# A change to a kernel

A Trainium2 kernel in raw Bass. Each change is traced through the code before it is run; then its result is given, and at the end why.

## The inputs

From the reference program:

~~~python
D_MODEL = 1024
BATCH = 1
SEQ = 1024
DEPTH = 1
DEC_BATCH = 8
DEC_SEQ = 8
PAST_LEN = 4096
PAGE_SIZE = 128
D_MIX = D_MODEL
D_ATTN = D_MIX // 2
D_CONV = D_MIX - D_ATTN
HEAD_DIM = 64
N_HEADS = D_ATTN // HEAD_DIM
N_IDX_HEADS = 8
IDX_DIM = 32
TOPK_MAX = 256
CONV_WIDTH = 3
D_FF = 4 * D_MODEL
N_BUCKETS = 32
MAX_DISTANCE = 128
Q_BLOCK = 128
EPS = 1e-6
ATTN_SCALE = HEAD_DIM ** -0.5
INDEX_SCALE = (IDX_DIM ** -0.5) * (N_IDX_HEADS ** -0.5)
SPLITS = (D_ATTN, D_ATTN, D_ATTN,
          N_IDX_HEADS * IDX_DIM, IDX_DIM,
          N_IDX_HEADS,
          D_CONV, D_CONV, D_CONV)
D_IN = sum(SPLITS)
kernel_name = "hymba_dsa_shortconv_decode_step"
_drawn_inputs = setup_inputs
def setup_inputs(seed: int = 0) -> dict:
    key = jax.random.key(seed)
    ks = jax.random.split(key, 20)
    n_pages = PAST_LEN // PAGE_SIZE
    in_use = DEC_BATCH * n_pages
    n_phys = in_use + max(1, in_use // 4)
    f32 = jnp.float32
    nrm = lambda k, shape, s=1.0: (jax.random.normal(k, shape, f32) * s)
    page_table = jax.random.permutation(ks[0], n_phys)[:in_use].reshape(DEC_BATCH, n_pages).astype(jnp.int32)
    return {
        "x_prompt": nrm(ks[1], (BATCH, SEQ, D_MODEL)),
        "x_sample": nrm(ks[2], (DEC_BATCH, DEC_SEQ, D_MODEL)),
        "cache_k": nrm(ks[3], (DEPTH, n_phys, PAGE_SIZE, N_HEADS, HEAD_DIM)),
        "cache_v": nrm(ks[4], (DEPTH, n_phys, PAGE_SIZE, N_HEADS, HEAD_DIM)),
        "cache_kidx": nrm(ks[5], (DEPTH, n_phys, PAGE_SIZE, IDX_DIM)),
        "state_conv": nrm(ks[6], (DEPTH, DEC_BATCH, CONV_WIDTH - 1, D_CONV)),
        "page_table": page_table,
        "rel_bias": nrm(ks[7], (N_BUCKETS, N_HEADS), 0.5),
        "g_mix": 1.0 + nrm(ks[8], (DEPTH, D_MODEL), 0.01),
        "w_in": nrm(ks[9], (DEPTH, D_MODEL, D_IN), D_MODEL ** -0.5),
        "conv_w": nrm(ks[10], (DEPTH, CONV_WIDTH, D_CONV), CONV_WIDTH ** -0.5),
        "w_out": nrm(ks[11], (DEPTH, D_MIX, D_MODEL), D_MIX ** -0.5),
        "g_mlp": 1.0 + nrm(ks[12], (DEPTH, D_MODEL), 0.01),
        "w_up": nrm(ks[13], (DEPTH, D_MODEL, D_FF), D_MODEL ** -0.5),
        "w_down": nrm(ks[14], (DEPTH, D_FF, D_MODEL), D_FF ** -0.5),
        "g_final": 1.0 + nrm(ks[15], (D_MODEL,), 0.01),
    }
def setup_inputs(seed=0):
    import zlib
    import numpy as np
    out = dict(_drawn_inputs(seed))
    spreads = {}
    factors = {}
    for name, (base, spread) in spreads.items():
        noise = np.random.default_rng([zlib.crc32(name.encode()), seed]).standard_normal(out[name].shape)
        drawn = base * np.exp(spread * noise) if base else spread * noise
        out[name] = __import__('jax').numpy.asarray(drawn.astype(out[name].dtype))
    for name, factor in factors.items():
        out[name] = (out[name] * factor).astype(out[name].dtype)
    return out
~~~

## The kernel

This version passes the check below. Parts that the changes do not touch are left out, as marked.

~~~python
from contextlib import ExitStack
import numpy as np
import concourse.bass as bass
from concourse import mybir
from concourse.alu_op_type import AluOpType as ALU
ACT = mybir.ActivationFunctionType
F32 = mybir.dt.float32
I32 = mybir.dt.int32
BF16 = mybir.dt.bfloat16
U16 = mybir.dt.uint16
U8 = mybir.dt.uint8
AX = mybir.AxisListType.X
ds = bass.ds
P = 128
D = 1024
KT = D // P
SEQ = 1024
NB = SEQ // P
DB, DS = 8, 8
SMP = DB * DS
TOK = SEQ + SMP
PAST, PAGE = 4096, 128
NPG = PAST // PAGE
NPAIR = NPG // 2
H, HD = 8, 64
IH, ID = 8, 32
DA = H * HD
# ... lines 28 to 30 left out
NBUCK, MAXDIST = 32, 128
# ... lines 32 to 34 left out
NEG = -1e30
LOW = -3.4028234663852886e38
TILES = [(t * P, min(P, TOK - t * P)) for t in range((TOK + P - 1) // P)]
NT = len(TILES)
CH = [(0, 384), (384, 384), (768, TOK - 768)]
CW = 384
# ... lines 41 to 47 left out
SEGW = [(i + 1) * P for i in range(FIRST, NB)]
NEWC = 2 * NPG * P // 4
SEGW.append(NEWC + SMP)
NSEG = len(SEGW)
SEGO = [sum(SEGW[:s]) for s in range(NSEG)]
SMPSEG = NSEG - 1
SCW = sum(SEGW)
# ... lines 55 to 62 stand in the diff
    c = np.zeros((P, KW), np.float32)
    c[:, K_ID:K_ID + P] = np.eye(P)
    c[:, K_ONE:K_ONE + P] = 1.0
    c[:, K_PAIR:K_PAIR + P] = (r[:, None] % 64) == (r[None, :] % 64)
    q = np.arange(SMP)
    own = (q[:, None] // DS == q[None, :] // DS) & (q[None, :] <= q[:, None])
# ... lines 69 to 74 stand in the diff
        nf = np.maximum(n, 1).astype(np.float32)
        large = half + (np.log(nf / np.float32(half)) / np.float32(math.log(MAXDIST / half))
# ... lines 77 to 82 left out
    ohs = np.zeros((NBUCK, 3, DS, P), np.float32)
# ... lines 84 to 96 left out
    sel = np.zeros((P, DB, P), np.float32)
    for b in range(DB):
        sel[r, b, (r // 64) * 64 + b * 8 + r % 8] = 1.0
# ... lines 100 to 106 stand in the diff
    UNITS.append(("idx", t, "act"))
    if t:
# ... lines 109 to 125 left out
for k, x, e in UNITS:
    _n[e] += 1
    UCNT.append(_n[e])
NPB = 6
# ... lines 130 to 140 stand in the diff
    ctx = ExitStack()
    with ctx:
        def sem(name):
            return ctx.enter_context(nc.semaphore(name))
        arena = ctx.enter_context(nc.sbuf_tensor("arena", [P, 53200], F32))
        psum = ctx.enter_context(nc.psum_tensor("psum", [P, 8, 512], F32))
# ... lines 147 to 149 left out
        def place(n, at=None):
            if at is None:
                at = top[0]
                top[0] += n
            return arena[:, at:at + n], at
        def v3(ap, **k):
            return ap.rearrange("p (a b) -> p a b", **k)
        xT_, XAT = place(KT * TOK)
        xT = v3(xT_, a=KT)
        nT_, NTAT = place(KT * TOK)
        nT = v3(nT_, a=KT)
        mixT_, MIXAT = place(KT * TOK)
        mixT = v3(mixT_, a=KT)
        const, _ = place(KW)
        ident = const[:, K_ID:K_ID + P]
        ones = const[:, K_ONE:K_ONE + P]
        pairsum = const[:, K_PAIR:K_PAIR + P]
        colsT, _ = place(NROWS)
# ... lines 168 to 174 stand in the diff
        kiw = v3(kiw_, a=NT)
# ... lines 176 to 182 stand in the diff
        pgidx_, _ = place(2)
        pgidx = pgidx_.bitcast(I32)
        small, _ = place(64)
# ... lines 186 to 191 left out
        ptb_, _ = place(DB * NPG)
        ptb = ptb_.bitcast(I32)
        mm = small[:, 48:50]
        gm = small[:, 50:51]
        nmx = small[:, 52:56]
        rs8_, _ = place(16)
        rs8 = v3(rs8_, a=2)
        rinv8, _ = place(8)
        ulast_, _ = place(4 * 18)
        ulast = v3(ulast_, a=4)
        kT_, KTAT = place(4 * (TOK + 64))
        kT = v3(kT_, a=4)
        V_, VAT = place(NT * DA)
        V = v3(V_, a=NT)
        QIAT = top[0]
        qiT_, _ = place(2 * TOK)
        qiT = v3(qiT_, a=2)
        kiT4, _ = place(TOK)
        krow_, KRAT = place(2 * 512)
        krow = v3(krow_, a=2)
        kirep_, _ = place(2 * P, KRAT + 512)
        kirep = v3(kirep_, a=2)
        W0 = top[0]
        slab, _ = place(2 * KT * 512)
        slab = slab.rearrange("p (s k c) -> p s k c", s=2, k=KT)
        uw = 2 + SEQ + DB * (2 + DS)
        ubuf, _ = place(uw)
# ... lines 219 to 221 left out
        xrow = [arena[:, MIXAT + 1024 * t:MIXAT + 1024 * (t + 1)] for t in range(8)] + [V_[:, 0:1024]]
        prow = krow_[0:NROWS, 0:P]
# ... lines 224 to 229 stand in the diff
        QiBD_, _ = place(2048, KTAT)
        QiBD = QiBD_.rearrange("p (b k h q) -> p b k h q", b=DB, k=4, h=IH)
        WB_, _ = place(1024, KTAT + 2048)
        WB = v3(WB_, a=DB)
        SEL_, _ = place(1024, KTAT + 3072)
        SEL = v3(SEL_, a=DB)
        wcol, _ = place(8, KTAT + 4096)
        relu_ = krow_
        relu = v3(relu_, a=2)
        urow_, _ = place(512, KRAT)
        SC, SCAT = place(SCW, XAT)
        seg = [SC[:, o:o + w] for o, w in zip(SEGO, SEGW)]
        junk = arena[:, XAT + SCW:XAT + SCW + 1584].bitcast(U8)
        eqb = arena[:, XAT + SCW + 1584:XAT + SCW + 2096].bitcast(BF16)
# ... lines 244 to 255 stand in the diff
        probT = pT_.rearrange("p (s k q) -> p s k q", s=2, k=NB)
        mnear_, _ = place(2048, W0 + 4096)
        mnear = mnear_.rearrange("p (h c) -> p h c", h=H)
        nbias_, _ = place(2048, W0 + 6144)
        nbias = nbias_.rearrange("p (h c) -> p h c", h=H)
        arow, _ = place(512, KRAT)
        rings = [place(4096, NTAT + 4096 * k)[0].rearrange("p (s k d) -> p s k d", s=4, k=2) for k in range(2)]
# ... lines 263 to 278 stand in the diff
        wdn = v3(arena[:, W0 + 4096:W0 + 8192], a=4)
        assert 8192 <= 4608 + 8 * DA
        hT_, _ = place(4 * TOK, MIXAT)
        hT = v3(hT_, a=4)
        yrow = [arena[:, MIXAT + 1024 * s:MIXAT + 1024 * (s + 1)] for s in range(2)]
        def bank(b):
            return psum[:, b, :]
        const_in, rows_in, ptab_in, pgidx_in = sem("const_in"), sem("rows_in"), sem("ptab_in"), sem("pgidx_in")
        rb_in, ohp_in, ohs_in, rows_turned = sem("rb_in"), sem("ohp_in"), sem("ohs_in"), sem("rows_turned")
        cols_ready, eps_set, x_turned, xt_dve = sem("cols_ready"), sem("eps_set"), sem("x_turned"), sem("xt_dve")
        xt_act, sq_ready, sq_used, root_ready = sem("xt_act"), sem("sq_ready"), sem("sq_used"), sem("root_ready")
        norm_ready, pj_ready, pj_act, pj_dve = sem("norm_ready"), sem("pj_ready"), sem("pj_act"), sem("pj_dve")
        kirep_ready, conv_done, v_ready, v_act = sem("kirep_ready"), sem("conv_done"), sem("v_ready"), sem("v_act")
        vst, kist, ust, dve_step = sem("vst"), sem("kist"), sem("ust"), sem("dve_step")
        act_step, wi_ready, wi_out, wi_in = sem("act_step"), sem("wi_ready"), sem("wi_out"), sem("wi_in")
        sel_in, ulast_ready, ulast_turned, urow_ready = sem("sel_in"), sem("ulast_ready"), sem("ulast_turned"), sem("urow_ready")
        ix_ready, ix_relu, ix_acc, causal_done = sem("ix_ready"), sem("ix_relu"), sem("ix_acc"), sem("causal_done")
# ... lines 296 to 311 stand in the diff
        y_turned, up_relu, yr_act, yr_dve = sem("y_turned"), sem("up_relu"), sem("yr_act"), sem("yr_dve")
        x_in = [sem(f"x_in{t}") for t in range(NT)]
        x2_in = [sem(f"x2_in{t}") for t in range(NT)]
        slab_in = [sem(f"slab_in{n}") for n in range(8)]
        kring_in = [sem(f"kring_in{s}") for s in range(4)]
        vring_in = [sem(f"vring_in{s}") for s in range(4)]
        kst = [sem("k_stored0"), sem("k_stored1")]
        yst = [sem("y_stored0"), sem("y_stored1")]
# ... lines 320 to 351 left out
        def _(sp):
# ... lines 353 to 385 left out
            sp.dma_start(btab, btsb[0:H, :].rearrange("h (o c) -> h o c", o=1).broadcast_to([H, P, 383])).then_inc(bt_out, 16)
            sp.wait_ge(wi_ready, 1)
            sp.dma_start(wscr, wis[0:SMP, NT - 1, :]).then_inc(wi_out, 16)
            sp.wait_ge(bs_done, 1)
            sp.dma_start(SEL_, a["c_sel"]).then_inc(sel_in, 16)
            sp.wait_ge(wi_out, 16)
            for k in range(2):
                for h in range(IH):
                    sp.dma_start(wcol[k * 64 + h * 8:k * 64 + h * 8 + 8, :],
                                 wscr[:, h].rearrange("(b q) -> q b", b=DB), allow_slow_non_contiguous=True).then_inc(wi_in, 16)
            sp.wait_ge(pj_ready, NFIRST)
            load_slab(2)
            sp.wait_ge(v_ready, NT)
# ... lines 399 to 402 left out
                sp.wait_ge(pj_ready, UPOS[LAST_OF_SLAB[n - 2]] + 1)
                load_slab(n)
# ... lines 405 to 410 stand in the diff
                    ptb[0:1, ds(i * 8, 8)], engines=[mybir.EngineType.SP], min_val=0, max_val=src.shape[0] - 1,
                    skip_runtime_bounds_check_because="the page table holds indices of physical pages")
                for s in range(4):
                    sp.wait_ge(used, i * 4 + s + 1)
                    for g in range(2):
                        sp.dma_start(ring[64 * g:64 * g + 64, s, :, :],
                                     src[ds(ids[2 * s + g], 1), :, :].rearrange("o r (k d) -> (o r) k d", k=2)).then_inc(ring_in[s], 16)
            with sp.Fori(0, VLAG // 2) as i:
                pages(i, ck, kring, kring_in, k_used)
            with sp.Fori(VLAG // 2, LGN // 2) as i:
                pages(i, ck, kring, kring_in, k_used)
                pages(i - VLAG // 2, cv, vring, vring_in, v_used)
            with sp.Fori(LGN // 2, NSTEP // 2) as i:
                pages(i - VLAG // 2, cv, vring, vring_in, v_used)
            sp.wait_ge(pv_done, LGN)
            sp.wait_ge(qk_ready, NTILE)
            for t in range(NT):
                sp.dma_start(xrow2[t][0:TILES[t][1], :], rows_of(xp, xs, t)).then_inc(x2_in[t], 16)
            sp.dma_start(wout, w_out_v).then_inc(wout_in, 16)
            sp.wait_ge(x2_turned, 2 * NT)
# ... lines 431 to 442 left out
        def _(pool):
# ... lines 444 to 447 left out
            pool.wait_ge(x_turned, 2 * NT)
# ... lines 449 to 483 left out
        def _(act):
# ... lines 485 to 543 left out
            for n in range(NIX):
# ... lines 545 to 549 left out
                if n % 6 == 5:
# ... lines 551 to 554 left out
                    act.activation(V[0:TILES[t][1], t, :], bank(6 + t % 2)[0:TILES[t][1], :], ACT.Copy).then_inc(v_act, 1)
            for half in range(2):
                for g in range(0, 8, 2):
# ... lines 558 to 560 left out
                    act.activation(kiTc[:, 4 * g:4 * g + 4, :], bank(6).rearrange("p (a b) -> p a b", a=4), ACT.Copy).then_inc(kc_act, 1)
# ... lines 562 to 568 left out
            act.wait_ge(act_step, 4)
# ... lines 570 to 582 stand in the diff
                    w = (i + 1) * P
                    act.wait_ge(lg_max, n + 1)
# ... lines 585 to 590 stand in the diff
                    if m >= 2:
# ... lines 592 to 598 stand in the diff
                               ACT.Copy).then_inc(x2_act, 1)
            act.wait_ge(wo_done, 3 * KT)
# ... lines 601 to 619 left out
        def _(pe):
# ... lines 621 to 628 left out
            pe.sem_inc(dn_ready, 1)
            pe.sem_inc(k_used, 4)
            pe.sem_inc(v_used, 4)
# ... lines 632 to 642 left out
            pe.wait_ge(xt_dve, NT)
            pe.wait_ge(xt_act, NT)
            pe.transpose(bank(7)[:, 0:NROWS], prow, ident[0:NROWS, 0:NROWS]).then_inc(rows_turned, 1)
            pe.wait_ge(rbd_ready, 1)
# ... lines 647 to 656 stand in the diff
                kind, x, e = UNITS[u]
# ... lines 658 to 732 left out
            for half in range(2):
# ... lines 734 to 744 left out
                def sums(n):
                    pe.wait_ge(si_relu, n + 1)
                    pe.matmul(bank(n % 4), WB[:, n // 4, :], relu[:, n % 2, :], start=(n < 4), stop=(n >= 28),
                              skip_group_check=True).then_inc(si_sum, 1)
# ... lines 749 to 761 left out
            for ch in range(4):
                i = pe.transpose(bank(6)[0:18, ch * P:(ch + 1) * P], ulast[:, ch, :], ident)
# ... lines 764 to 778 stand in the diff
                s = m % 4
                pe.wait_ge(kring_in[s], 32 * (m // 4 + 1))
                for kk in range(2):
                    if m:
                        pe.wait_ge((kt_act, kt_dve)[kk], m)
# ... lines 784 to 823 stand in the diff
                w = (i_ + 1) * P
# ... lines 825 to 832 left out
            def turn(n, g):
# ... lines 834 to 837 left out
                if bank2[0]:
                    pe.wait_ge(*bank2[0])
# ... lines 840 to 843 left out
            def values(n):
# ... lines 845 to 850 left out
                for k in range(i_ + 1):
                    i = pe.matmul(bank(3)[:, h * HD:(h + 1) * HD], probT[:, n % 2, k, :], V[:, k, h * HD:(h + 1) * HD],
# ... lines 853 to 860 stand in the diff
                    values(n - 2)
                if n < LGN:
# ... lines 863 to 896 stand in the diff
                    pe.wait_ge(*bank2[0])
# ... lines 898 to 901 left out
            pe.wait_ge(*bank2[0])
            pe.wait_ge(*bank6[0])
# ... lines 904 to 911 stand in the diff
                        i = pe.transpose(bank((2 * t + g) % 8)[:, k * P:k * P + w], xrow2[t][0:w, (4 * g + k) * P:(4 * g + k + 1) * P],
                                         ident[0:w, 0:w])
                    i.then_inc(x2_turned, 1)
            pe.wait_ge(x2_dve, NT)
            pe.wait_ge(x2_act, NT)
# ... lines 917 to 925 left out
            pe.wait_ge(wo_done, 3 * KT)
# ... lines 927 to 961 left out
        def _(dve):
            steps = [0, 0]
            def link(ins):
                ins.then_inc(dve_step, 1)
                steps[1] += 1
                dve.wait_ge(dve_step, steps[0] + steps[1])
# ... lines 968 to 975 left out
            dve.sem_inc(y_done, 1)
# ... lines 977 to 983 left out
            dve.wait_ge(rb_in, 32)
# ... lines 985 to 994 stand in the diff
                w = TILES[t][1]
# ... lines 996 to 998 left out
                dve.tensor_copy(kirep[0:w, t % 2, :].rearrange("p (a b) -> p a b", a=4),
                                kiw[0:w, t:t + 1, 0:ID].broadcast_to([w, 4, ID])).then_inc(kirep_ready, 1)
# ... lines 1001 to 1086 left out
            dve.tensor_tensor(WB, SEL, wcol.rearrange("p (b o) -> p b o", o=1).broadcast_to([P, DB, P]), ALU.mult).then_inc(wb_ready, 1)
# ... lines 1088 to 1093 left out
            dve.wait_ge(si_sum, 32)
            for q in range(4):
# ... lines 1096 to 1102 stand in the diff
            dc, dn = cnt[:, SMPSEG:NSEG], SMPSEG
            def both_halves():
# ... lines 1105 to 1137 left out
            smp = seg[SMPSEG]
# ... lines 1139 to 1151 left out
            link(dve.scalar_tensor_tensor(out=smp, in0=smp, scalar=thr[:, SMPSEG:NSEG], in1=TZ, op0=ALU.is_gt, op1=ALU.add))
            for pair in range(2):
# ... lines 1154 to 1160 stand in the diff
                e, cu = eqb[:, 0:w], cum[:, 0:w]
                link(dve.tensor_scalar(e, seg[s], th, None, ALU.is_equal))
# ... lines 1163 to 1165 left out
                dve.tensor_scalar(seg[s], seg[s], NEG, None, ALU.mult).then_inc(sel_done, 1)
# ... lines 1167 to 1171 left out
            conv_out(3)
            dve.wait_ge(ulast_turned, 1)
# ... lines 1174 to 1193 stand in the diff
                dve.wait_ge(lg_ready, n + 1)
# ... lines 1195 to 1206 left out
                if far:
                    m = seg[i_ - FIRST][:, 0:far]
                    dve.tensor_tensor_reduce(pr[:, 0:far], v[:, 0:far], m, 1.0, LOW, ALU.add, ALU.max, mm[:, 0:1]).then_inc(dve_step, 1)
# ... lines 1210 to 1222 left out
            def block_row(i_):
# ... lines 1224 to 1228 left out
                dve.tensor_tensor(arow.rearrange("p (h d) -> p h d", h=H), bank(3).rearrange("p (h d) -> p h d", h=H),
                                  rinv8.rearrange("p (h o) -> p h o", o=1).broadcast_to([P, H, HD]), ALU.mult).then_inc(arow_ready, 1)
            def block_cols(i_):
                dve.wait_ge(arow_turned, i_ + 1)
                dve.tensor_copy(mixT[:, 0:4, i_ * P:(i_ + 1) * P], bank(2).rearrange("p (a b) -> p a b", a=4)).then_inc(blk_done, 1)
# ... lines 1234 to 1302 stand in the diff
                    block_cols(STEP_TURN[n])
            for t, (o, w) in enumerate(TILES):
                dve.wait_ge(x2_turned, 2 * t + 1)
                dve.tensor_copy(xT[:, 0:4, o:o + w], bank((2 * t) % 8).rearrange("p (a b) -> p a b", a=4)[:, :, 0:w]).then_inc(x2_dve, 1)
            for u in range(3 * KT):
# ... lines 1308 to 1310 left out
                dve.tensor_tensor(xT[:, j, o:o + w], bank(u % 6)[:, 0:w], xT[:, j, o:o + w], ALU.add).then_inc(wo_done, 1)
            rms(1)
            with dve.Fori(0, 8) as g:
                for u in range(24):
# ... lines 1315 to 1317 left out
                    dve.tensor_tensor(xT[:, j, o:o + w], bank(u % 6)[:, 0:w], xT[:, j, o:o + w], ALU.add).then_inc(y_done, 1)
# ... lines 1319 to 1342 left out
~~~

## The check

Each version is built for the chip and then run in the instruction-level simulator with its race detector on. The run must end, and the outputs must be finite and agree with the reference within bounds. A version can fail by a data race, a semaphore race, a deadlock, NaN or inf, wrong values, a read of memory that it has not written, or a refusal by the build. The simulator fills memory that was never written with NaN and refuses most reads of bytes that still belong to an earlier tile. The race detector takes semaphore waits and drains, with what follows from them, as order. Queue order serves between TensorE's matmuls and transposes, except in the row-tile case below; on another engine it does not order a compute instruction's write after an earlier compute instruction's read, whatever the distance. It also counts as data races, when nothing orders them, two engines on one PSUM bank and 32-partition quadrant, reads included; two matmuls from different row tiles of one tiling mode into one bank and quadrant; and two Pool instructions in which different Q7 cores both read or both write the same 16 partitions, the cores being counted from each operand's start partition. A wait on an engine's compute instruction covers its earlier compute instructions. Most reads of SBUF or PSUM bytes last written under another tensor's name are refused, padding included.

## Change 1, to the kernel above

~~~diff
--- before.py
+++ after.py
@@ -55,8 +55,8 @@
 TIEBITS = 13
 R_GMIX, R_GMLP, R_GFIN, R_CW, R_ST = 0, KT, 2 * KT, 3 * KT, 3 * KT + 3 * (DC // P)
 NROWS = R_ST + DB * 2 * (DC // P)
-K_ID, K_ONE, K_PAIR, K_M01, K_NF, K_CAUS = 0, 128, 256, 384, 448, 512
-KW = 768
+K_ID, K_ONE, K_PAIR, K_M01, K_NF, K_CAUS, K_SQ = 0, 128, 256, 384, 448, 512, 768
+KW = 776
 def build_constants():
     import math
     r = np.arange(P)
@@ -69,6 +69,13 @@
     c[:SMP, K_M01:K_M01 + SMP] = own
     c[:SMP, K_NF:K_NF + SMP] = np.where(own, 0.0, LOW)
     c[:, K_CAUS + P:K_CAUS + 2 * P] = np.where(r[None, :] <= r[:, None], 0.0, NEG)
+    c[:SMP, K_SQ:K_SQ + DS] = (q[:, None] % DS) == np.arange(DS)[None, :]
+    one = np.uint16(0x3F80)
+    seld = np.zeros((P, DB, P), np.uint16)
+    for b in range(DB):
+        mine = (r[:, None] // 64 == r[None, :] // 64) & (r[:, None] % 64 // 8 == b) & (r[:, None] % 8 == r[None, :] % 8)
+        seld[:, b, :] = mine * one
+    own_head = ((q[:, None] // DS) == (np.arange(DA)[None, :] // HD)) * one
     def bucket(dist):
         n = np.maximum(dist, 0)
         half = NBUCK // 2
@@ -100,7 +107,7 @@
     ints = np.zeros((P, 64), np.int32)
     ints[:, :31] = 1 << (30 - np.arange(31))
     return {"c_main": c, "c_ohp": ohp, "c_ohs": ohs.reshape(NBUCK, -1), "c_rank": rank.astype(np.uint16),
-            "c_sel": sel.reshape(P, -1), "c_ints": ints,
+            "c_sel": sel.reshape(P, -1), "c_seld": seld.reshape(P, -1), "c_bd": own_head.astype(np.uint16), "c_ints": ints,
             "c_tie": np.broadcast_to(2.0 ** (TIEBITS - 1 - np.arange(16, dtype=np.float32)), (P, 16)).copy()}
 UNITS = []
 for t in range(NT):
@@ -130,11 +137,15 @@
 LAST_OF_SLAB = {2: ("k", NT - 1), 3: ("q", (3, 2)), 4: ("bg", (0, 2)), 5: ("bg", (1, 2))}
 VLAG = 10
 LGN = NB * H
-NSTEP = LGN + VLAG
+NSTEP = LGN + VLAG + 1
 NTILE = DB * NPAIR
 STEP_MAX = {H * (b + 1): b for b in range(DB)}
 STEP_SUM = {H * (b + 1) + 2: b for b in range(DB)}
-STEP_OUT = {H * (b + 2) + 1: b for b in range(DB)}
+STEP_OUT = {H * (b + 1) + VLAG: b for b in range(DB)}
+QKN, _q = [], 0
+for _s in range(NSTEP):
+    _q += _s < LGN or _s in STEP_OUT
+    QKN.append(_q)
 STEP_ROW = {H * (i + 1) + 1: i for i in range(NB)}
 STEP_TURN = {H * (i + 1) + 2: i for i in range(NB)}
 def build(nc, a, outs):
@@ -168,7 +179,7 @@
         ints_, _ = place(64)
         ints = ints_.bitcast(I32)
         tieb, _ = place(16)
-        sq_, _ = place(2 * CW)
+        sq_, SQAT = place(2 * CW)
         sq = v3(sq_, a=2)
         root, _ = place(CW)
         kiw_, _ = place(NT * NIDX)
@@ -176,7 +187,6 @@
         wis_, _ = place(NT * IH)
         wis = v3(wis_, a=NT)
         bS_, _ = place(192)
-        bS = bS_.rearrange("p (t q h) -> p t q h", t=3, q=DS)
         rbd, _ = place(8)
         rb31, _ = place(8)
         cnt2, _ = place(8)
@@ -224,6 +234,8 @@
         ohp, _ = place(383, VAT + 1024)
         btsb, _ = place(383, VAT + 1408)
         ohs, _ = place(3072, KTAT)
+        RQ_, _ = place(512, KTAT + 3072)
+        RQ = RQ_.rearrange("p (q h r) -> p q h r", q=DS, h=H)
         kx, _ = place(4096, MIXAT)
         kiTc_, _ = place(4096, MIXAT + 4096)
         kiTc = v3(kiTc_, a=32)
@@ -244,12 +256,10 @@
         assert SCW + 2096 <= KT * TOK
         RANK = arena[:, QIAT:QIAT + 1056].bitcast(U16)
         TZ = arena[:, QIAT + 1056:QIAT + 2112].bitcast(U16)
-        TM, _ = place(NEWC + SMP, QIAT)
         cum = arena[:, QIAT + 2112:QIAT + 2624].bitcast(U16)
-        MS_, _ = place(2048, QIAT)
-        MS = MS_.rearrange("p (g k b q) -> p g k b q", g=NPAIR, k=2, b=DB)
-        MSn_, _ = place(64, QIAT + 2048)
-        MSn = MSn_.rearrange("p (b q) -> p b q", b=DB)
+        TM = arena[:, QIAT:QIAT + 1056].bitcast(BF16)
+        QB_, _ = place(2048, QIAT + 1056)
+        QB = QB_.rearrange("p (b a c) -> p b a c", b=DB, a=4)
         pr_, _ = place(2048, W0)
         prob = v3(pr_, a=2)
         pT_, _ = place(2048, W0 + 2048)
@@ -263,16 +273,20 @@
         kring, vring = rings
         KTb_, _ = place(2048, W0 + 8192)
         KTb = KTb_.rearrange("p (s a k) -> p s a k", s=4, a=4)
-        NTL = 2 * NPAIR + 1
-        L_, _ = place(2 * NTL * 64, XAT + SEGO[SMPSEG])
-        L = L_.rearrange("p (s t c) -> p s t c", s=2, t=NTL)
-        assert SEGO[SMPSEG] + 2 * NTL * 64 <= KT * TOK
-        QB_, _ = place(512, QIAT + 2112)
-        QB = QB_.rearrange("p (b a c) -> p b a c", b=DB, a=4)
-        pmx, _ = place(128, KRAT + 512)
-        psm, _ = place(64, KRAT + 640)
-        rinvs = [place(64, KRAT + 704 + 64 * k)[0] for k in range(2)]
-        diag, _ = place(64, KRAT + 832)
+        LW = NPAIR * P + SMP
+        L_, LAT = place(2 * LW, XAT + SEGO[SMPSEG])
+        L = v3(L_, a=2)
+        own_head_u = arena[:, LAT + 2 * LW:LAT + 2 * LW + DA // 2].bitcast(U16)
+        own_head = arena[:, LAT + 2 * LW:LAT + 2 * LW + DA // 2].bitcast(BF16)
+        assert SEGO[SMPSEG] + 2 * LW + DA // 2 <= KT * TOK
+        seld_u = arena[:, KRAT + 512:KRAT + 1024].bitcast(U16)
+        seld = v3(arena[:, KRAT + 512:KRAT + 1024].bitcast(BF16), a=DB)
+        PTd_, _ = place(2 * 384, SQAT)
+        PTd = v3(PTd_, a=2)
+        od, _ = place(DA, NTAT + 8192)
+        dst_, _ = place(32, SQAT + 768)
+        dmax = v3(dst_[:, 0:18], a=2)
+        dmx, dsw, dneg, dsum, drs = dst_[:, 18:19], dst_[:, 19:20], dst_[:, 20:22], dst_[:, 22:24], dst_[:, 24:26]
         xrow2 = [arena[:, W0 + 1024 * t:W0 + 1024 * (t + 1)] for t in range(NT)]
         wout = v3(arena[:, KTAT:KTAT + 8192], a=KT)
         wup = v3(arena[:, W0:W0 + 4096], a=KT)
@@ -296,16 +310,16 @@
         kx_in, kx_turned, kc_act, kc_dve = sem("kx_in"), sem("kx_turned"), sem("kc_act"), sem("kc_dve")
         wb_ready, qib_ready, si_ready, si_relu = sem("wb_ready"), sem("qib_ready"), sem("si_ready"), sem("si_relu")
         si_sum, sc_out, rank_in, sel_done = sem("si_sum"), sem("sc_out"), sem("rank_in"), sem("sel_done")
-        ms_turned, ms_done, rbd_ready, bt_ready = sem("ms_turned"), sem("ms_done"), sem("rbd_ready"), sem("bt_ready")
+        rbd_ready, bt_ready = sem("rbd_ready"), sem("bt_ready")
         bt_sb, bt_out, nbias_in, bs_ready = sem("bt_sb"), sem("bt_out"), sem("nbias_in"), sem("bs_ready")
         bs_done, mnear_ready, lg_ready, lg_max = sem("bs_done"), sem("mnear_ready"), sem("lg_ready"), sem("lg_max")
         p_ready, pt_ready, pt_act, pt_dve = sem("p_ready"), sem("pt_ready"), sem("pt_act"), sem("pt_dve")
         pv_done, arow_ready, arow_turned, blk_done = sem("pv_done"), sem("arow_ready"), sem("arow_turned"), sem("blk_done")
+        seld_in, pd_ready, pd_done, od_ready = sem("seld_in"), sem("pd_ready"), sem("pd_done"), sem("od_ready")
+        rq_ready, mx_ready, kt_used = sem("rq_ready"), sem("mx_ready"), sem("kt_used")
         qb_ready, k_used, v_used, kt_ready = sem("qb_ready"), sem("k_used"), sem("v_used"), sem("kt_ready")
         kt_act, kt_dve, qk_ready, l_done = sem("kt_act"), sem("kt_dve"), sem("qk_ready"), sem("l_done")
-        new_ready, new_done, pmx_ready, pmx_turned = sem("new_ready"), sem("new_done"), sem("pmx_ready"), sem("pmx_turned")
-        diag_ready, gmax_ready, sub_done, exp_done = sem("diag_ready"), sem("gmax_ready"), sem("sub_done"), sem("exp_done")
-        psm_ready, sum_ready, rinv_done, o_done = sem("psm_ready"), sem("sum_ready"), sem("rinv_done"), sem("o_done")
+        exp_done = sem("exp_done")
         wout_in, x2_turned, x2_dve, x2_act = sem("wout_in"), sem("x2_turned"), sem("x2_dve"), sem("x2_act")
         wup_in, wdn_in, wo_ready, wo_done = sem("wup_in"), sem("wdn_in"), sem("wo_ready"), sem("wo_done")
         up_ready, h_ready, dn_ready, y_done = sem("up_ready"), sem("h_ready"), sem("dn_ready"), sem("y_done")
@@ -405,6 +419,9 @@
             sp.wait_ge(pj_ready, len(UNITS))
             sp.wait_ge(bt_out, 16)
             sp.dma_start(nbias, bass.AP(btab.tensor, P - 1, [[382, P], [383 * P, H], [1, 2 * P]])).then_inc(nbias_in, 16)
+            sp.dma_start(own_head_u[0:SMP, :], a["c_bd"]).then_inc(seld_in, 16)
+            sp.wait_ge(ust, 32)
+            sp.dma_start(seld_u, a["c_seld"]).then_inc(seld_in, 16)
             sp.wait_ge(ptab_in, 48)
             def pages(i, src, ring, ring_in, used):
                 _, ids = nc.values_load_multi_w_load_instructions(
@@ -570,13 +587,17 @@
             def kt_evac(m):
                 act.wait_ge(kt_ready, m + 1)
                 if m >= 2:
-                    act.wait_ge(qk_ready, m - 1)
+                    act.wait_ge(kt_used, m - 1)
                 act.activation(KTb[:, (2 * m) % 4, :, :], bank(4).rearrange("p (a b) -> p a b", a=4), ACT.Copy).then_inc(kt_act, 1)
             for n in range(NSTEP):
-                if n - 1 in STEP_MAX:
-                    b = STEP_MAX[n - 1]
-                    act.wait_ge(sub_done, b + 1)
-                    act.activation(L[:, b % 2, :, :], L[:, b % 2, :, :], ACT.Exp).then_inc(exp_done, 1)
+                if VLAG <= n < LGN + VLAG:
+                    act.wait_ge(pd_ready, n - VLAG + 1)
+                    if n >= VLAG + 2:
+                        act.wait_ge(v_used, 4 + 2 * (n - VLAG - 1))
+                    i = act.activation(PTd[:, n % 2, 0:256], bank(2)[:, 0:256], ACT.Copy)
+                    if (n - VLAG) % H == 0:
+                        i = act.activation(PTd[0:SMP, n % 2, 256:384], bank(2)[0:SMP, 256:384], ACT.Copy)
+                    i.then_inc(pd_done, 1)
                 if n < LGN:
                     kt_evac(2 * n)
                     i, h = divmod(n, H)
@@ -585,6 +606,11 @@
                     act.activation(prob[:, n % 2, 0:w], prob[:, n % 2, 0:w], ACT.Exp, bias=nmx[:, n % 4:n % 4 + 1],
                                    accum_out=rs8[:, i % 2, h:h + 1]).then_inc(p_ready, 1)
                     kt_evac(2 * n + 1)
+                if n in STEP_MAX:
+                    b = STEP_MAX[n]
+                    act.wait_ge(mx_ready, b + 1)
+                    act.activation(L[:, b % 2, :], L[:, b % 2, :], ACT.Exp, bias=dneg[:, b % 2:b % 2 + 1],
+                                   accum_out=dsum[:, b % 2:b % 2 + 1]).then_inc(exp_done, 1)
                 if 1 <= n <= LGN:
                     m = n - 1
                     act.wait_ge(pt_ready, ptc[m] + 1)
@@ -592,7 +618,7 @@
                         act.wait_ge(pv_done, m - 1)
                     k = min(4, m // H + 1)
                     act.activation(probT[:, m % 2, 0:k, :], bank(2).rearrange("p (a b) -> p a b", a=4)[:, 0:k, :], ACT.Copy).then_inc(pt_act, 1)
-            act.wait_ge(o_done, DB)
+            act.wait_ge(l_done, QKN[-1])
             for t, (o, w) in enumerate(TILES):
                 act.wait_ge(x2_turned, 2 * t + 2)
                 act.activation(xT[:, 4:8, o:o + w], bank((2 * t + 1) % 8).rearrange("p (a b) -> p a b", a=4)[:, :, 0:w],
@@ -647,10 +673,13 @@
             pe.wait_ge(ohp_in, 16)
             pe.matmul(bank(5)[0:H, 0:383], rbd[0:NBUCK, :], ohp[0:NBUCK, :], start=True, stop=True).then_inc(bt_ready, 1)
             pe.wait_ge(ohs_in, 16)
+            pe.wait_ge(rq_ready, 1)
             for t in range(3):
+                out = bank(6)[64 * t:64 * t + 64, 0:P] if t < 2 else bank(6)[0:64, P:P + SMP]
                 for q in range(DS):
-                    i = pe.matmul(bank(6)[:, (t * DS + q) * H:(t * DS + q + 1) * H], ohs[0:NBUCK, (t * DS + q) * P:(t * DS + q + 1) * P],
-                                  rbd[0:NBUCK, :], start=True, stop=True)
+                    o = (t * DS + q) * P
+                    i = pe.matmul(out, RQ_[0:NBUCK, q * 64:(q + 1) * 64], ohs[0:NBUCK, o:o + out.shape[1]],
+                                  start=(q == 0), stop=(q == DS - 1), skip_group_check=True)
             i.then_inc(bs_ready, 1)
             rms(0)
             def unit(u):
@@ -764,15 +793,9 @@
             i.then_inc(ulast_turned, 1)
             pe.wait_ge(pj_act, _n["act"])
             pe.wait_ge(pj_dve, _n["dve"])
+            pe.wait_ge(urow_ready, 1)
             pe.wait_ge(sel_done, 1)
-            for g in range(4):
-                for k in range(4):
-                    pp = 4 * g + k
-                    i = pe.transpose(bank(g)[:, k * P:(k + 1) * P], TM[:, pp * P:(pp + 1) * P], ident)
-                i.then_inc(ms_turned, 1)
-            pe.transpose(bank(4)[0:SMP, 0:P], TM[:, NEWC:NEWC + SMP], ident).then_inc(ms_turned, 1)
-            pe.wait_ge(urow_ready, 1)
-            pe.wait_ge(ms_done, 5)
+            pe.wait_ge(seld_in, 32)
             pe.wait_ge(qb_ready, 1)
             bank6, bank2 = [None], [None]
             def k_turn(m):
@@ -784,40 +807,57 @@
                     for k in range(4):
                         i = pe.transpose(bank(4 + kk)[:, k * P:(k + 1) * P], kring[:, s, kk, k * P:(k + 1) * P], ident)
                     i.then_inc((kt_ready, k_used)[kk], 1)
-            def k_logits(m):
-                b = m // NPAIR
-                if bank6[0]:
-                    pe.wait_ge(*bank6[0])
+            def k_logits(n, tt):
+                m = 2 * n + tt
+                b, c = m // NPAIR, tt * P
+                bias = m % NPAIR == NPAIR - 1
+                pe.matmul(bank(6)[:, c:c + P], seld[:, b, :], TM[:, (m % NPAIR) * P:(m % NPAIR + 1) * P], start=True, stop=False,
+                          skip_group_check=True)
+                if bias:
+                    pe.matmul(bank(6)[:, c:c + P], ident, bS_[:, 0:P], start=False, stop=False, skip_group_check=True)
                 for kk in range(2):
                     pe.wait_ge((kt_act, kt_dve)[kk], m + 1)
                     for k in range(4):
-                        o = kk * 64 + k * 16
-                        i = pe.matmul(bank(6)[:, o:o + 16], KTb[:, (2 * m + kk) % 4, k, :], QB[:, b, k, :], start=True, stop=True)
-                i.then_inc(qk_ready, 1)
-                bank6[0] = (l_done, m + 1)
+                        i = pe.matmul(bank(6)[64 * kk:64 * kk + 64, c:c + P], QB[:, b, k, :], KTb[:, (2 * m + kk) % 4, k, :],
+                                      start=False, stop=(k == 3), skip_group_check=True)
+                i.then_inc(kt_used, 1)
             def new_logits(b):
-                if bank6[0]:
-                    pe.wait_ge(*bank6[0])
+                o = bank(6)[:, 256:256 + SMP]
+                pe.matmul(o, seld[:, b, :], TM[:, NEWC:NEWC + SMP], start=True, stop=False, skip_group_check=True)
+                pe.matmul(o[0:64, :], ident[0:64, 0:64], bS_[0:64, P:P + SMP], start=False, stop=False, skip_group_check=True)
                 for k in range(4):
-                    i = pe.matmul(bank(6)[:, k * 16:(k + 1) * 16], kT[:, k, SEQ:SEQ + P], QB[:, b, k, :], start=True, stop=True)
-                i.then_inc(new_ready, 1)
-                bank6[0] = (new_done, b + 1)
-            def vals(m):
+                    pe.matmul(o[0:64, :], QB[:, b, k, :], kT[:, k, SEQ:TOK], start=False, stop=(k == 3), skip_group_check=True)
+            def fold(b):
+                pe.wait_ge(od_ready, b + 1)
+                for k in range(4):
+                    i = pe.matmul(bank(6)[:, 320 + 8 * k:328 + 8 * k], od[0:SMP, k * P:(k + 1) * P], const[0:SMP, K_SQ:K_SQ + DS],
+                                  start=True, stop=True)
+                return i
+            def p_turn(n):
+                j = n - VLAG
+                b, t = j // H, 2 * (j % H)
+                pe.wait_ge(exp_done, b + 1)
+                if bank2[0]:
+                    pe.wait_ge(*bank2[0])
+                for k in range(2):
+                    i = pe.transpose(bank(2)[:, k * P:(k + 1) * P], L[:, b % 2, (t + k) * P:(t + k + 1) * P], ident)
+                if t == 0:
+                    i = pe.transpose(bank(2)[0:SMP, 256:384], L[:, b % 2, NPAIR * P:LW], ident)
+                i.then_inc(pd_ready, 1)
+                bank2[0] = (pd_done, j + 1)
+            def vals(n, tt):
+                j = n - VLAG
+                m = 2 * j + tt
                 b, s = m // NPAIR, m % 4
-                ls = b % 2
+                pe.wait_ge(pd_done, j + 1)
                 if m % NPAIR == 0:
-                    pe.wait_ge(exp_done, b + 1)
                     if b:
-                        pe.wait_ge(o_done, b)
-                    for k in range(4):
-                        pe.matmul(bank(7)[:, k * 16:(k + 1) * 16], V[:, NT - 1, k * P:(k + 1) * P],
-                                  L[:, ls, NTL - 1, k * 16:(k + 1) * 16], start=(k == 0), stop=False, skip_group_check=True)
+                        pe.wait_ge(od_ready, b)
+                    pe.matmul(bank(7)[0:64, :], PTd[0:SMP, n % 2, 256:320], V[0:SMP, NT - 1, :], start=True, stop=False)
                 pe.wait_ge(vring_in[s], 32 * (m // 4 + 1))
                 for kk in range(2):
-                    for k in range(4):
-                        i = pe.matmul(bank(7)[:, k * 16:(k + 1) * 16], vring[:, s, kk, k * P:(k + 1) * P],
-                                      L[:, ls, 2 * (m % NPAIR) + kk, k * 16:(k + 1) * 16],
-                                      start=False, stop=(m % NPAIR == NPAIR - 1 and kk == 1), skip_group_check=True)
+                    i = pe.matmul(bank(7)[0:64, :], PTd[:, n % 2, tt * P + kk * 64:tt * P + kk * 64 + 64], vring[:, s, kk, :],
+                                  start=False, stop=(m % NPAIR == NPAIR - 1 and kk == 1))
                 i.then_inc(v_used, 1)
             def logits(n):
                 i_, h = divmod(n, H)
@@ -853,8 +893,8 @@
                                   start=(k == 0), stop=(k == i_))
                 i.then_inc(pv_done, 1)
             for n in range(NSTEP):
-                if n % H == 0 and n < LGN:
-                    new_logits(n // H)
+                if VLAG <= n < LGN + VLAG:
+                    p_turn(n)
                 if n < LGN:
                     k_turn(2 * n)
                 if 2 <= n < LGN + 2:
@@ -863,34 +903,30 @@
                     if n % H == 0:
                         pe.wait_ge(mnear_ready, 1)
                     logits(n)
-                if n >= VLAG:
-                    vals(2 * (n - VLAG))
+                if VLAG <= n < LGN + VLAG:
+                    vals(n, 0)
+                if n < LGN or n in STEP_OUT:
+                    if bank6[0]:
+                        pe.wait_ge(*bank6[0])
+                    if n in STEP_OUT:
+                        i = fold(STEP_OUT[n])
+                        if n >= LGN:
+                            i.then_inc(qk_ready, 1)
                 if n < LGN:
-                    k_logits(2 * n)
+                    if n % H == 0:
+                        new_logits(n // H)
+                    k_logits(n, 0)
                     k_turn(2 * n + 1)
                 if 1 <= n <= LGN:
                     turn(n - 1, 0)
-                if n >= VLAG:
-                    vals(2 * (n - VLAG) + 1)
+                if VLAG <= n < LGN + VLAG:
+                    vals(n, 1)
                 if n < LGN:
-                    k_logits(2 * n + 1)
-                if n in STEP_MAX:
-                    b = STEP_MAX[n]
-                    pe.wait_ge(pmx_ready, b + 1)
-                    pe.wait_ge(*bank6[0])
-                    pe.transpose(bank(6)[:, 0:P], pmx, ident).then_inc(pmx_turned, 1)
+                    k_logits(n, 1)
+                    pe.sem_inc(qk_ready, 1)
+                bank6[0] = (l_done, QKN[n])
                 if 1 <= n <= LGN:
                     turn(n - 1, 1)
-                if n in STEP_MAX:
-                    pe.wait_ge(diag_ready, b + 1)
-                    pe.matmul(bank(6)[:, 128:192], ones[0:64, :], diag[0:64, :], start=True, stop=True).then_inc(gmax_ready, 1)
-                    bank6[0] = (sub_done, b + 1)
-                if n in STEP_SUM:
-                    b = STEP_SUM[n]
-                    pe.wait_ge(psm_ready, b + 1)
-                    pe.wait_ge(*bank6[0])
-                    pe.matmul(bank(6)[:, 256:320], ones, psm, start=True, stop=True).then_inc(sum_ready, 1)
-                    bank6[0] = (rinv_done, b + 1)
                 if n in STEP_TURN:
                     i_ = STEP_TURN[n]
                     pe.wait_ge(arow_ready, i_ + 1)
@@ -904,8 +940,6 @@
             for t, (o, w) in enumerate(TILES):
                 pe.wait_ge(x2_in[t], 16)
                 for g in range(2):
-                    if (2 * t + g) == 7:
-                        pe.wait_ge(o_done, DB)
                     if t >= 4:
                         pe.wait_ge((x2_dve, x2_act)[g], t - 3)
                     for k in range(4):
@@ -985,10 +1019,15 @@
             dve.tensor_tensor(rbd[0:NBUCK, :], rbd[0:NBUCK, :], rb31[0:NBUCK, :], ALU.subtract).then_inc(rbd_ready, 1)
             dve.wait_ge(bt_ready, 1)
             dve.tensor_copy(btsb[0:H, :], bank(5)[0:H, 0:383]).then_inc(bt_sb, 1)
+            dve.wait_ge(rbd_ready, 1)
+            link(dve.memset(RQ_[0:NBUCK, :], 0.0))
+            for q in range(DS):
+                i = dve.tensor_copy(RQ[0:NBUCK, q, :, q], rbd[0:NBUCK, :])
+            i.then_inc(rq_ready, 1)
             dve.wait_ge(bs_ready, 1)
-            dve.tensor_copy(bS_, bank(6)[:, 0:192]).then_inc(bs_done, 1)
+            dve.tensor_copy(bS_[:, 0:P], bank(6)[:, 0:P])
+            dve.tensor_copy(bS_[0:64, P:P + SMP], bank(6)[0:64, P:P + SMP]).then_inc(bs_done, 1)
             rms(0)
-            dve.memset(V[64:128, NT - 1, :], 0.0)
             link(dve.memset(ubuf[:, 0:2], 0.0))
             stc = colsT[:, R_ST:NROWS].rearrange("p (b s c) -> p b s c", b=DB, s=2)
             def kirep_make(t):
@@ -1096,7 +1135,6 @@
                 i = dve.tensor_copy(seg[SMPSEG][:, q * 512:(q + 1) * 512], bank(q))
             i.then_inc(sc_out, 1)
             dve.wait_ge(sc_out, 1)
-            link(dve.memset(kT[:, :, TOK:TOK + 64], 0.0))
             dve.wait_ge(causal_done, NB - FIRST)
             candi, thri, gei = cand.bitcast(I32), thr.bitcast(I32), ge.bitcast(I32)
             link(dve.memset(cand, 0.0))
@@ -1154,7 +1192,8 @@
                 dve.tensor_scalar(TM[:, 0:NEWC].rearrange("p (g m a) -> p g m a", g=NPG, a=2)[:, :, :, pair],
                                   smp[:, pair * 1024:(pair + 1) * 1024].rearrange("p (m g) -> p g m", g=NPG),
                                   -1.0, -NEG, ALU.add, ALU.mult)
-            dve.tensor_scalar(TM[:, NEWC:], smp[:, NEWC:], -1.0, -NEG, ALU.add, ALU.mult).then_inc(sel_done, 1)
+            dve.memset(TM[64:128, NEWC:NEWC + SMP], NEG)
+            dve.tensor_scalar(TM[0:64, NEWC:NEWC + SMP], smp[0:64, NEWC:NEWC + SMP], -1.0, -NEG, ALU.add, ALU.mult).then_inc(sel_done, 1)
             for s in range(SMPSEG):
                 w = SEGW[s]
                 th = thr[:, s:s + 1]
@@ -1174,20 +1213,14 @@
             dve.wait_ge(kst[0], 16 * 5)
             dve.wait_ge(kst[1], 16 * 4)
             dve.tensor_copy(urow_[0:18, :], bank(6)[0:18, :]).then_inc(urow_ready, 1)
-            dve.wait_ge(ms_turned, 5)
-            for g in range(4):
-                dve.tensor_copy(MS_[:, g * 512:(g + 1) * 512], bank(g)).then_inc(ms_done, 1)
-            link(dve.memset(MSn_[64:128, :], NEG))
-            dve.tensor_copy(MSn_[0:SMP, :], bank(4)[0:SMP, 0:64]).then_inc(ms_done, 1)
-            dve.wait_ge(ms_done, 5)
-            dve.wait_ge(ust, 32)
-            dve.memset(pmx[:, 64:P], 0.0)
             link(dve.memset(QB_, 0.0))
             for e in range(2):
                 for k in range(4):
-                    i = dve.tensor_copy(QB[64 * e:64 * e + 64, :, k, 8 * e:8 * e + 8],
+                    h = 2 * k + e
+                    i = dve.tensor_copy(QB[64 * e:64 * e + 64, :, k, 8 * h:8 * h + 8],
                                         mixT[64 * e:64 * e + 64, k, SEQ:TOK].rearrange("p (b q) -> p b q", b=DB))
             i.then_inc(qb_ready, 1)
+            dve.wait_ge(ust, 32)
             def logit_max(n):
                 i_, h = divmod(n, H)
                 w = (i_ + 1) * P
@@ -1234,69 +1267,55 @@
             def kt_evac(m):
                 dve.wait_ge(k_used, m + 5)
                 if m >= 2:
-                    dve.wait_ge(qk_ready, m - 1)
+                    dve.wait_ge(kt_used, m - 1)
                 dve.tensor_copy(KTb[:, (2 * m + 1) % 4, :, :], bank(5).rearrange("p (a b) -> p a b", a=4)).then_inc(kt_dve, 1)
-            def l_evac(m):
-                b, pp = divmod(m, NPAIR)
-                dve.wait_ge(qk_ready, m + 1)
-                src = bank(6)[:, 0:128].rearrange("p (k h q) -> p k h q", k=2, h=H)
-                for k in range(2):
-                    msk = MS[:, pp, k, b, :].rearrange("p (o q) -> p o q", o=1).broadcast_to([P, H, DS])
-                    i = dve.tensor_tensor(L[:, b % 2, 2 * pp + k, :].rearrange("p (h q) -> p h q", h=H), src[:, k, :, :], msk, ALU.add)
+            def swap_halves(src):
+                dve.tensor_copy(dsw[0:64, :], src[64:128, :])
+                link(dve.tensor_copy(dsw[64:128, :], src[0:64, :]))
+            def l_evac(n):
+                dve.wait_ge(qk_ready, QKN[n])
+                if n < LGN:
+                    b, j = divmod(n, H)
+                    if n >= 2 * H:
+                        dve.wait_ge(pd_ready, n - 2 * H + 1)
+                    if j == 0:
+                        dve.tensor_scalar(L[:, b % 2, NPAIR * P:LW], bank(6)[:, 256:256 + SMP], 1.0, None, ALU.mult,
+                                          op1=ALU.max, accum_out=dmax[:, b % 2, H:H + 1])
+                    i = dve.tensor_scalar(L[:, b % 2, 2 * j * P:(2 * j + 2) * P], bank(6)[:, 0:256], 1.0, None, ALU.mult,
+                                          op1=ALU.max, accum_out=dmax[:, b % 2, j:j + 1])
+                if n in STEP_OUT:
+                    b = STEP_OUT[n]
+                    i = dve.tensor_copy(mixT[:, 0:4, SEQ + b * DS:SEQ + (b + 1) * DS],
+                                        bank(6)[:, 320:352].rearrange("p (a q) -> p a q", a=4))
                 i.then_inc(l_done, 1)
             for n in range(NSTEP):
+                if n in STEP_OUT:
+                    b = STEP_OUT[n]
+                    dve.wait_ge(v_used, NPAIR * (b + 1) + 4)
+                    dve.scalar_tensor_tensor(out=od[0:SMP, :], in0=bank(7)[0:SMP, :], scalar=drs[0:SMP, b % 2:b % 2 + 1],
+                                             in1=own_head[0:SMP, :], op0=ALU.mult, op1=ALU.mult).then_inc(od_ready, 1)
                 if n in STEP_MAX:
                     b = STEP_MAX[n]
-                    ls = b % 2
-                    dve.wait_ge(l_done, NPAIR * (b + 1))
-                    for t in range(3):
-                        lt = L[:, ls, NTL - 3 + t, :].rearrange("p (h q) -> p h q", h=H)
-                        i = dve.tensor_tensor(lt, lt, bS[:, t, :, :].rearrange("p q h -> p h q"), ALU.add)
-                    link(i)
-                    dve.tensor_reduce(pmx[:, 0:64], L[:, ls, :, :].rearrange("p t c -> p c t"), AX, ALU.max).then_inc(pmx_ready, 1)
-                if n % H == 0 and n < LGN:
-                    b = n // H
-                    dve.wait_ge(new_ready, b + 1)
-                    if b >= 2:
-                        dve.wait_ge(v_used, 4 + NPAIR * (b - 2) + 1)
-                    dve.tensor_tensor(L[:, b % 2, NTL - 1, :].rearrange("p (h q) -> p h q", h=H),
-                                      bank(6)[:, 0:64].rearrange("p (h q) -> p h q", h=H),
-                                      MSn[:, b:b + 1, :].broadcast_to([P, H, DS]), ALU.add).then_inc(new_done, 1)
+                    dve.wait_ge(l_done, QKN[n - 1])
+                    link(dve.tensor_reduce(dmx, dmax[:, b % 2, :], AX, ALU.max))
+                    swap_halves(dmx)
+                    link(dve.tensor_tensor(dmx, dmx, dsw, ALU.max))
+                    dve.tensor_scalar(dneg[:, b % 2:b % 2 + 1], dmx, -1.0, None, ALU.mult).then_inc(mx_ready, 1)
+                if n in STEP_SUM:
+                    b = STEP_SUM[n]
+                    ps = dsum[:, b % 2:b % 2 + 1]
+                    dve.wait_ge(exp_done, b + 1)
+                    swap_halves(ps)
+                    link(dve.tensor_tensor(dsw, ps, dsw, ALU.add))
+                    link(dve.reciprocal(drs[:, b % 2:b % 2 + 1], dsw))
                 if n < LGN:
                     kt_evac(2 * n)
                     logit_max(n)
-                    l_evac(2 * n)
                     kt_evac(2 * n + 1)
-                    l_evac(2 * n + 1)
-                if n in STEP_MAX:
-                    b = STEP_MAX[n]
-                    dve.wait_ge(pmx_turned, b + 1)
-                    link(dve.tensor_reduce(gm[0:64, :], bank(6)[0:64, 0:P], AX, ALU.max))
-                    dve.tensor_scalar(diag[0:64, :], ident[0:64, 0:64], gm[0:64, :], None, ALU.mult).then_inc(diag_ready, 1)
+                if n < LGN or n in STEP_OUT:
+                    l_evac(n)
                 if 1 <= n <= LGN:
                     turn(n - 1)
-                if n in STEP_MAX:
-                    dve.wait_ge(gmax_ready, b + 1)
-                    dve.tensor_tensor(L[:, b % 2, :, :], L[:, b % 2, :, :],
-                                      bank(6)[:, 128:192].rearrange("p (o c) -> p o c", o=1).broadcast_to([P, NTL, 64]), ALU.subtract).then_inc(sub_done, 1)
-                if n in STEP_SUM:
-                    b = STEP_SUM[n]
-                    dve.wait_ge(exp_done, b + 1)
-                    dve.tensor_reduce(psm, L[:, b % 2, :, :].rearrange("p t c -> p c t"), AX, ALU.add).then_inc(psm_ready, 1)
-                    dve.wait_ge(sum_ready, b + 1)
-                    if b:
-                        dve.wait_ge(o_done, b)
-                    dve.reciprocal(rinvs[b % 2], bank(6)[:, 256:320]).then_inc(rinv_done, 1)
-                if n in STEP_OUT:
-                    b = STEP_OUT[n]
-                    dve.wait_ge(rinv_done, b + 1)
-                    dve.wait_ge(v_used, NPAIR * (b + 1) + 4)
-                    for e in range(2):
-                        pr_ = slice(64 * e, 64 * e + 64)
-                        i = dve.tensor_tensor(mixT[pr_, 0:4, SEQ + b * 8:SEQ + b * 8 + 8],
-                                              bank(7)[pr_, 0:64].rearrange("p (a c) -> p a c", a=4)[:, :, 8 * e:8 * e + 8],
-                                              rinvs[b % 2][pr_, :].rearrange("p (a c) -> p a c", a=4)[:, :, 8 * e:8 * e + 8], ALU.mult)
-                    i.then_inc(o_done, 1)
                 if n in STEP_ROW:
                     block_row(STEP_ROW[n])
                 if n in STEP_TURN:
~~~

### Trace

1. Hunks in order.
   - Constants: K_SQ, KW=776, c_seld, c_bd.
   - Steps: NSTEP=75, STEP_OUT, QKN.
   - SBUF: RQ, bf16 TM, QB of 2048, row-major L, own_head, seld, PTd, od, dst. Removed: MS, pmx, psm, diag.
   - Semaphores: seld_in, pd_ready, pd_done, od_ready, rq_ready, mx_ready, kt_used come in; ms_*, new_*, pmx_*, o_done and others go.
   - SP: two DMAs plus a ust wait.
   - ACT: PTd evacuation, Exp with bias, kt_evac on kt_used, final wait on l_done.
   - PE: bias by RQ, k_logits, new_logits, fold, p_turn, vals, and qk_ready once per step.
   - DVE: RQ, bS_, TM, QB, l_evac, max, sum and od.

2. Space. SEGO[SMPSEG] is 33*128=4224 if FIRST=2. LW=2112, so 4224+4224+256=8704, exactly KT*TOK, and the assert holds. own_head starts at 8448, past eqb's end at 8432. The placed total grows by 8 words. KTb ends near 53030 of 53200, taking NIDX as 40. The lines after ubuf are left out, so the full total cannot be formed.

3. RQ. It sits at KTAT+3072, just behind ohs. DVE waits rbd_ready, links the memset, copies eight strided blocks and increments rq_ready; PE waits on it. DVE's earlier wait is bt_ready, which PE raises first, so there is no cycle. SEL_ reuses the bytes only after bs_done. Column h*8+q matches QB's 8*h+q. The upper half of bS_[:,128:192] is unwritten, and PE reads only [0:64] of it. This is sound.

4. TM and seld. Output row (kk,h,q) takes TM row 64*kk+8*b+q, the old MS index. Both operands are bf16, and 0 times -1e30 is 0. PE's `wait_ge(sel_done, 1)` covers the memset of rows 64:128 and both pair writes. seld lands on relu and krow bytes after ust 32, which follows urow_ready, ulast_turned and the kst waits. PE waits seld_in at 32, the sum of both DMAs.

5. QB spans QIAT+1056 to QIAT+3104, over TZ, cum and part of kiT4. Is anything still reading there? ulast_turned follows the indexer matmuls on PE. The link on the TZ reader is printed. The cum readers are mostly on left-out lines, but the in-place `seg[s]` multiply has to follow them. No failure shows here.

6. L and exp. QKN[7]=8, QKN[63]=64, QKN[66]=65, QKN[74]=66. At n=8, DVE waits l_done 8, reduces, swaps halves and raises mx_ready; ACT runs Exp and raises exp_done; PE's p_turn(10) waits for exp_done 1. At n=16, DVE overwrites slot 0 block 0 after pd_ready 1. At n=64, batch 7's maximum waits for l_done 64. The order holds.

7. PTd. At n=12, ACT waits v_used 4+2*1=6, which is the four credits plus the two values of j=0, the earlier user of slot 0. At n=18, vals waits od_ready 1, and DVE raises it at the top of step 18 after v_used 20. At the end, n=74 writes od for batch 7 after v_used 132. Bank 2 alternates through pd_done and the turn semaphores. This closes.

8. Bank 6 groups run one after another. The first seld matmul starts each region and later ones add. A later start clears bits of the bank but not finished data, as the Trainium skill's PSUM page says. The K=64 matmuls all start at row 0, so no second row tile of that mode appears.

9. qk_ready. Old k_logits had `i.then_inc(qk_ready, 1)` per page pair, 128 in all. Now the last matmul carries kt_used, and `pe.sem_inc(qk_ready, 1)` stands alone once per step. Does DVE's l_evac(n) know that k_logits(n,1) has completed? Its nearest other wait is kt_used >= 2n in kt_evac(2n+1), two short of 2n+2. The PSUM page says an increment on a sequencer-only instruction fires at dispatch, not at completion. If `sem_inc` is such an instruction, the read of bank 6 races the last matmuls. The printed lines do not settle how `sem_inc` is built.

10. Who else waits on qk_ready? ACT and DVE kt_evac moved to kt_used. DVE l_evac waits at most QKN[74]=66. SP still has, after the page loops, `sp.wait_ge(pv_done, LGN)` and `sp.wait_ge(qk_ready, NTILE)`, which no hunk touches. NTILE = DB*NPAIR = 8*16 = 128.

11. The increments, summed: 64 from steps n=0..63 through sem_inc; fold attaches one only when n >= LGN, at n=66 and n=74, which makes 2. The total is 66. Folds at 18, 26, 34, 42, 50 and 58 add nothing. QKN agrees with 66. Since 66 is below 128, SP's wait is never met.

12. Consequence. SP issues neither the xrow2 loads nor wout. PE passes its last bank waits and stops at `pe.wait_ge(x2_in[t], 16)` for t=0. ACT and DVE stop at x2_turned. The page loops themselves finish, since they use k_used and v_used (final 132 each), so the hang comes right after step 74.

13. Remaining places. fold's SQ columns sum rows (h,q) onto q, and own_head keeps each head's 64 columns, so mixT gets the old layout. The removed o_done wait for bank 7 is replaced by fold's od_ready. The final ACT wait, l_done 66, is reachable.

14. Weighing. The SP wait for 128 against 66 increments fails on every schedule. The standalone increment could be flagged as a race earlier, but that depends on its treatment. The forecast is a hang at SP's qk_ready wait.

Verdict before the run: it deadlocks (chance of passing: 3 in 100).

### Result

The version failed with a data race.

~~~text
PsumBankConflict: PSUM bank conflict (core 0): DVE READ(psum) and the earlier PE WRITE(psum) both use PSUM bank 6, partitions 0-31, and nothing orders them: the earlier instruction is PE instruction #1068 and engine DVE is only synchronized with PE instructions through #1067.
Prior Instruction I-3768 :  PE Matmult out=[dt.float32@psum_set+3200:[[4096, 128], [1, 128]]] in=[dt.bfloat16@arena_set+77132:[[106400, 128], [1, 128]], dt.bfloat16@arena_set+84556:[[106400, 128], [1, 128]]] start_tensor_calc=True stop_tensor_calc=False tile_size=(128, 128) tile_position=(0, 0) 
Current Instruction I-10229 : DVE TensorScalarPtr wait:S[qk_ready]>=1 out=[dt.float32@arena_set+6272:[[53200, 128], [1, 64]], dt.float32@arena_set+27844:[[53200, 128], [1, 1]]] in=[dt.float32@psum_set+3328:[[4096, 128], [1, 64]], 1] op0=AluOpType.mult reverse0=False op1=AluOpType.max reverse1=False apply_transpose=False is_tensor_scalar_addr=False is_scalar_tensor_tensor=False is_tensor_tensor_scan=False negate_second_output=False 
~~~

## Trying a fix

Step 9: at n=0 `wait:S[qk_ready]>=1` is met by the bare `sem_inc`, covering PE only through #1067, not #1068, the seld matmul of `k_logits(0, 1)`. A completion count must serve: `kt_used` 2n+2. Steps 10 and 11's SP wait needs `kt_used` too.

~~~diff
--- before.py
+++ after.py
@@ -441,5 +441,5 @@
                 pages(i - VLAG // 2, cv, vring, vring_in, v_used)
             sp.wait_ge(pv_done, LGN)
-            sp.wait_ge(qk_ready, NTILE)
+            sp.wait_ge(kt_used, NTILE)
             for t in range(NT):
                 sp.dma_start(xrow2[t][0:TILES[t][1], :], rows_of(xp, xs, t)).then_inc(x2_in[t], 16)
@@ -924,5 +924,4 @@
                 if n < LGN:
                     k_logits(n, 1)
-                    pe.sem_inc(qk_ready, 1)
                 bank6[0] = (l_done, QKN[n])
                 if 1 <= n <= LGN:
@@ -1274,5 +1273,8 @@
                 link(dve.tensor_copy(dsw[64:128, :], src[0:64, :]))
             def l_evac(n):
-                dve.wait_ge(qk_ready, QKN[n])
+                if n < LGN:
+                    dve.wait_ge(kt_used, 2 * n + 2)
+                else:
+                    dve.wait_ge(qk_ready, QKN[n] - LGN)
                 if n < LGN:
                     b, j = divmod(n, H)
~~~

The last matmul of `k_logits(n, 1)` raises `kt_used` to 2n+2, which covers every bank 6 write of the step, the fold included. The late folds raise `qk_ready` to 1 at n=66 and 2 at n=74, matching QKN[n]-LGN. SP's 128 equals the final `kt_used`. No space changes. The remaining risk is a later fault, since the run stopped at n=0, in the softmax, the value path or left-out lines. Chance of passing: 75 in 100.

The patched version passed the check.

The check accepts the patched version, which was not run on a chip. The patch cures the race: `l_evac` now waits for a completion raised by the step's last matmul, or by the fold at n=66 and n=74. The cover through #1067 that the try credits to the bare `sem_inc` is what DVE's `k_used` wait in `kt_evac(1)` gives: in program order the last transpose of `k_turn(1)` stands just before the seld matmul. The patch gives up nothing of the change, and the wait adds no order beyond what the reads of bank 6 need. The SP hunk was not run alone, so the hang rests on the count.

## Why change 1 failed

The rule comes from the Trainium skill's PSUM page: an increment on a sequencer-only instruction can fire while a matmul is in flight. Unless a wait or a drain ahead of it already covers the producer, a completion signal has to ride on the producing instruction, on a later matmul in the same queue, since matmuls complete in program order, or on a drain. Before the change `i.then_inc(qk_ready, 1)` sat on the last matmul of each page pair, and that protected the DVE read.

The columns written and read at n=0 are disjoint, but bank and quadrant are the same. A chip can be harmed too: if the accesses overlap, a collision error and wrong data, and the following read of columns 0:256 can be stale (not run).

The trace in hindsight. Step 14 went wrong. It ranked the SP hang above the race, although the race stands at step 0 and the hang only after the page loops. Step 9 had the right pair but left it open: "The printed lines do not settle how `sem_inc` is built." The code contrasts `pe.sem_inc(qk_ready, 1)`, tied to no matmul, with `i.then_inc(kt_used, 1)`, and the PSUM page lists semaphore operations among the sequencer-only instructions.

Step 9 also named the wrong nearest cover. `dve.wait_ge(k_used, m + 5)` with m=2n+1 demands 2n+6 and covers the transposes of `k_turn(2n+1)`. That leaves all nine matmuls of `k_logits(n, 1)` uncovered, or ten with the bias.

Steps 10 to 12 recount correctly. By that count the hang is a real second fault, never reached because the race stopped the check first. The patched version does not have it, since SP waits `kt_used`, which receives 128.

To carry over. When a change replaces an increment attached to a matmul with a standalone `sem_inc`, check what completion each waiter still gets from attached increments, and total the increments against every remaining wait on that semaphore. Rank two certain faults by when each is reached.
